# A change to a kernel

A Trainium2 kernel in raw Bass. Each change is traced through the code before it is run; then its result is given, and at the end why.

## The inputs

From the reference program:

~~~python
D_MODEL = 1024
BATCH = 1
SEQ = 256
DEPTH = 2
HEAD_DIM = 64
EPS = 1e-6
SWA_Q_HEADS = 8
SWA_KV_HEADS = 2
SWA_GROUP = SWA_Q_HEADS // SWA_KV_HEADS
WINDOW = 128
BLOCK = 128
SWA_WIDTH = SWA_Q_HEADS * HEAD_DIM
KV_WIDTH = SWA_KV_HEADS * HEAD_DIM
SSM_WIDTH = D_MODEL // 2
SSM_GROUP_CH = 16
SSM_GROUPS = SSM_WIDTH // SSM_GROUP_CH
SSM_STATE = 64
DT_MIN = 0.001
DT_MAX = 0.1
EVEN_IN = SWA_WIDTH + 2 * KV_WIDTH + SSM_WIDTH
EVEN_MIX = SWA_WIDTH + SSM_WIDTH
SB_HEADS = D_MODEL // HEAD_DIM
SB_WIDTH = SB_HEADS * HEAD_DIM
SB_BLOCK = 128
D_FF = -(-8 * D_MODEL // (3 * 256)) * 256
N_EVEN = (DEPTH + 1) // 2
N_ODD = DEPTH // 2
DEPTH_2 = 1
GLA_HEADS = 4
GLA_DK = 64
GLA_DV = 128
GLA_LOWRANK = 16
GLA_TAU = 16.0
GLA_CHUNK = 64
MOBA_HEADS = 8
MOBA_DH = 64
MOBA_BLOCK = 256
MOBA_TOPK = 3
MOBA_QCHUNK = 128
REL_BUCKETS = 32
REL_MAX_DIST = 128
MEM_LEN = 256
MEM_HEADS = 4
MEM_DH = 128
N_GROUPS = 4
EXPERTS_PER_GROUP = 8
N_EXPERTS = N_GROUPS * EXPERTS_PER_GROUP
def setup_inputs(seed=0):
    out = dict(first_inputs(seed))
    for name, value in second_inputs(seed + 1).items():
        if name != "x":
            out[name + "_2"] = value
    return out
def setup_inputs(seed=0):
    import zlib
    import numpy as np
    out = dict(_drawn_inputs(seed))
    spreads = {}
    factors = {'even_norm': 3.682,
     'q_norm': 5.761,
     'k_norm': 8.0,
     'sinks': 4.31,
     'ssm_a_re': 56.502,
     'ssm_c_im': 2.692,
     'ssm_b_glu': 8.0,
     'odd_norm': 2.729,
     'g_mem_2': 8.0,
     'g_mix_2': 3.109,
     'b_alpha_2': 3.601,
     'g_gla_head_2': 3.69,
     'g_cross_2': 8.0,
     'b_router_group_2': 28.896,
     'b_router_expert_2': 57.288,
     'g_final_2': 8.057,
     'g_moe_2': 8.0,
     'w_router_group_2': 2.77,
     'w_router_expert_2': 2.835}
    for name, (base, spread) in spreads.items():
        noise = np.random.default_rng([zlib.crc32(name.encode()), seed]).standard_normal(out[name].shape)
        drawn = base * np.exp(spread * noise) if base else spread * noise
        out[name] = __import__('jax').numpy.asarray(drawn.astype(out[name].dtype))
    for name, factor in factors.items():
        out[name] = (out[name] * factor).astype(out[name].dtype)
    return out
~~~

## The kernel

This version passes the check below. Parts that the changes do not touch are left out, as marked.

~~~python
from contextlib import ExitStack
import math
import numpy as np
import concourse.bass as bass
from concourse import mybir
F32 = mybir.dt.float32
F32R = mybir.dt.float32r
I32 = mybir.dt.int32
U32 = mybir.dt.uint32
ALU = mybir.AluOpType
ACT = mybir.ActivationFunctionType
AX = mybir.AxisListType
P = 128
T = 256
D = 1024
KT = D // P
# ... lines 17 to 31 left out
UNIT = 256
FFN_UNITS = D_FF // UNIT
SLOTS = 32
TEAM = P // SLOTS
TEAMS = N_EXPERTS // TEAM
TEAM_PIECES = TEAM * 6
# ... lines 38 to 57 left out
TILE_PLAN = ([("cols", ["v"]), ("norm0", VA * 2), ("u", ["a"] * 2), ("kv", ["a"]), ("q", ["a"] * 2),
# ... lines 59 to 76 left out
        TILE_COUNT[_name] = _i + 1
        TILE_WHO.append(_w)
ROW_NORM = {0: 0, 1: 8, 2: 16, 3: 24, 4: 32, 6: 40, 7: 48, 5: 56}
# ... lines 80 to 85 stand in the diff
    exact = REL_BUCKETS // 2
    nf = np.maximum(n, 1).astype(np.float32)
    large = exact + (np.log(nf / exact) / math.log(REL_MAX_DIST / exact) * (REL_BUCKETS - exact)).astype(np.int32)
# ... lines 89 to 92 left out
        self.engine, self.sem, self.count = engine, sem, 0
# ... lines 94 to 99 left out
def build(nc, a, out):
    with ExitStack() as ctx:
        def sb(name, shape, dt=F32):
            return ctx.enter_context(nc.sbuf_tensor(name, shape, dt))
# ... lines 104 to 107 left out
        def sem(name):
            return ctx.enter_context(nc.semaphore(name))
        ring_byte = next_byte()
        ring = sb("ring", [P, RING, PIECE])
        X = sb("X", [P, 2, D])
        XN = sb("XN", [P, 2, D])
        HT_byte = next_byte()
# ... lines 115 to 121 stand in the diff
        scan_chunks = sb("scan_chunks", [P, T])
        causal = sb("causal", [P, P], I32)
        one = sb("one", [P, 1])
        iota8 = sb("iota8", [P, 8])
        sinks = sb("sinks_b", [P, 16])
        router_b = sb("router_b", [P, 36])
        router_w = sb("router_w", [P, KT, 36])
# ... lines 129 to 134 stand in the diff
        ssm = sb("ssm", [P, 24, 16])
        ARENA = 16900
        arena_byte = next_byte()
        arena = sb("arena", [P, ARENA])
        def at(first, *shape):
            n = int(np.prod(shape))
            assert first + n <= ARENA
            v = arena[:, first:first + n]
            if len(shape) == 2:
                return v.rearrange("p (a b) -> p a b", a=shape[0])
            if len(shape) == 3:
                return v.rearrange("p (a b c) -> p a b c", a=shape[0], b=shape[1])
            return v
        rows = arena[0:ROWS, 12160:12288]
        Ec, Es = at(0, 16, T), at(4096, 16, T)
        scr = at(8192, 16, T)
        uT = at(12288, 4, T)
        qkv = at(13312, 2, 768)
        Bre, Bim, Cre, Cim = (at(14848 + 512 * i, 4, P) for i in range(4))
        braw = at(15872, 2, 256)
# ... lines 155 to 162 left out
        oq, ok, ov = at(0, 8, T), at(2048, 8, T), at(4096, 2, D)
        S1, A1, R1 = at(6144, 8, 384), at(9216, 8, 384), at(12288, 8, 384)
        g_q, g_k, g_v, g_r = at(0, 2, T), at(512, 2, T), at(1024, 2, 512), at(2048, 2, 512)
        m_q, m_k, m_v = at(3072, 4, T), at(4096, 4, T), at(5120, 2, 512)
        g_la, g_b, g_d1, g_d2 = at(6144, 2, T), at(6656, 2, T), at(7168, 2, T), at(7680, 2, T)
        g_x = [at(8192 + 512 * i, 2, T) for i in range(4)]
        g_kl, g_att, g_st, g_o = at(10240, 2, T), at(10752, 2, 4, P), at(11776, 2, 3, P), at(12544, 2, 4, P)
        g_gain = at(13568, 512)
        alrT = at(14080, T)
        S2, PT2 = at(6144, 8, 384), at(9216, 8, 384)
        g_osq = at(14336, 2, 4, P)
        sig = [at(c, 2, T) for c in (15360, 15872, 0, 512, 1024, 1536, 2048, 2560)]
        ptmp = at(10240, 2, 512)
        mem_raw = at(12288, 2, D)
        HTm = at(7168, KT, T)
        c_q, c_k, c_v, S3, PT3 = at(0, 4, T), at(1024, 4, T), at(2048, 2, 512), at(3072, 4, 512), at(5120, 4, 512)
        GE, GH, HB = at(8192, 2, 512), at(9216, 2, 512), at(10240, 2, 512)
        piece_hi = sb_over("piece_hi", [P, 4, PIECE], arena_byte, 0)
        piece_lo = [sb_over(f"piece_lo{i}", [P, PIECE], ring_byte, PIECE * i) for i in range(RING)]
        HT_hi, HT_lo = sb_over("HT_hi", [P, KT, T], arena_byte, 13312), sb_over("HT_lo", [P, KT, T], HT_byte, 0)
        HB_hi, HB_lo = (sb_over("HB_hi", [P, 2, 512], arena_byte, 15360),
# ... lines 184 to 190 stand in the diff
        rounds_i = need[:, 15:16].bitcast(I32)
        gfin = at(12288, D)
        rt = at(14848, 256)
        BT = XN[:, :, :].rearrange("p a (h k) -> p (a h) k", k=T)
        ps = ctx.enter_context(nc.psum_tensor("ps", [P, 8, 512], F32))
        bias_dram = nc.dram_tensor("bias_rows", (8, P, 384), F32, kind="Internal").ap()
        loaded = [sem(f"slot{i}_loaded") for i in range(RING)]
        piece_used = sem("piece_used")
        x_loaded, mem_loaded = sem("x_loaded"), sem("mem_loaded")
        rows_loaded, ssm_loaded, misc_loaded = sem("rows_loaded"), sem("ssm_loaded"), sem("misc_loaded")
        b_loaded = sem("b_loaded")
# ... lines 202 to 207 stand in the diff
        mean_sq, normed = sem("mean_square_ready"), sem("normed_ready")
        head_sq = sem("head_square_ready")
        mix_full, residual = sem("mix_full"), sem("residual_ready")
# ... lines 211 to 230 left out
        rt_arg, rt_exp, rt_w = sem("router_args"), sem("router_exp"), sem("route_w_ready")
        moe_consts, ranked = sem("moe_constants"), sem("ranks_and_rounds_ready")
        m_step, m_sel, m_round = sem("moe_vector_step"), sem("slots_chosen"), sem("ranks_lowered")
# ... lines 234 to 240 stand in the diff
        fin = sem("final_ready")
        v_order, a_order, g_order = sem("vector_order"), sem("scalar_order"), sem("gpsimd_order")
        def full_count(name, i):
# ... lines 244 to 247 left out
        def bank(name, i):
            return ps[:, TILE_NO[(name, i)] % 4, :]
        def open_tile(pe, name, i):
            n = TILE_NO[(name, i)]
            if n >= 4:
                pe.wait_ge(emptied[TILE_WHO[n - 4]], TILE_WHO[:n - 3].count(TILE_WHO[n - 4]))
# ... lines 254 to 257 left out
        def wait_emptied(eng, name, i):
            who, n = emptied_count(name, i)
            eng.wait_ge(emptied[who], n)
# ... lines 261 to 264 left out
        def over_teams(eng, first, team, lower=None):
# ... lines 266 to 273 left out
            rounds = eng.value_load(rounds_i[0:1, :], min_val=1, max_val=T // SLOTS)
# ... lines 275 to 282 left out
        def _(sp):
            def load(k, src, t=0, it=None):
                if k == RING - 4:
                    sp.wait_ge(bank_full, full_count("swa_o", 1))
                if k >= RING:
                    need = k - RING + 1
                    sp.wait_ge(piece_used, need if it is None else it * RING + need)
# ... lines 290 to 304 left out
            def ffn(name, layer):
                base = FIRST_PIECE[name]
                wg = a["ffn_w_gate"][layer].rearrange("(k p) n -> p k n", p=P)
                wu = a["ffn_w_up"][layer].rearrange("(k p) n -> p k n", p=P)
                wd = a["ffn_w_down"][layer].rearrange("(j k p) n -> j p k n", p=P, k=2)
                load(base, wg[:, :, 0:UNIT])
                load(base + 1, wu[:, :, 0:UNIT])
                for u in (1, 2):
                    load(base + 3 * u - 1, wg[:, :, u * UNIT:(u + 1) * UNIT])
                    load(base + 3 * u, wu[:, :, u * UNIT:(u + 1) * UNIT])
                    load(base + 3 * u + 1, wd[u - 1])
                with sp.Fori(0, (FFN_UNITS - 3) // 4) as it:
                    for i in range(4):
                        k = base + 3 * (3 + i) - 1
                        load(k, wg[:, :, bass.ds(it * (4 * UNIT) + (3 + i) * UNIT, UNIT)], it=it)
                        load(k + 1, wu[:, :, bass.ds(it * (4 * UNIT) + (3 + i) * UNIT, UNIT)], it=it)
                        load(k + 2, a["ffn_w_down"][layer][bass.ds(it * (4 * UNIT) + (2 + i) * UNIT, UNIT), :]
                             .rearrange("(k p) n -> p k n", p=P), it=it)
                load(base + 3 * FFN_UNITS - 1, wd[FFN_UNITS - 1])
            def moe():
                base = FIRST_PIECE["moe"]
                wg = a["w_exp_gate_2"][0].rearrange("e d f -> (e d) f")
                wu = a["w_exp_up_2"][0].rearrange("e d f -> (e d) f")
                wd = a["w_exp_down_2"][0].rearrange("e f n -> (e f) n")
                def team(g, it, look):
                    k = base
                    def put(src):
                        nonlocal k
                        sp.wait_ge(piece_used, g * TEAM_PIECES + (k - RING + 1))
# ... lines 334 to 348 stand in the diff
            group("u", w0, 768, 2)
            sp.wait_ge(rows_loaded, 16 * ROW_LOADS)
            sp.wait_ge(s_ops, 1)
# ... lines 352 to 370 left out
            for half in range(2):
                for i, name in enumerate(("odd_q", "odd_k", "odd_v")):
                    group(f"{name}{half}", a["odd_w_in"][0], D * i + 512 * half, 2)
# ... lines 374 to 387 left out
            for tb in range(2):
                sp.wait_ge(fin, tb + 1)
                sp.dma_start(out[0, tb * P:(tb + 1) * P, :], XN[:, tb, :]).then_inc(out_stored, 16)
            sp.wait_ge(out_stored, 32)
        @block.gpsimd
        def _(pool):
            o = Order(pool, g_order)
            o.mark(pool.memset(ident[:, :], 0.0))
# ... lines 396 to 406 left out
            pool.affine_select(out=ident[:, :], in_=ident[:, :], compare_op=ALU.not_equal, fill=1.0, base=0,
# ... lines 408 to 430 left out
            for j in range(STATE_TILES):
# ... lines 432 to 435 left out
                    pool.wait_ge(s_y, j - 1)
                for n, (x, y) in enumerate(((gre, Ec), (gim, Es), (gre, Es), (gim, Ec))):
# ... lines 438 to 443 stand in the diff
                .then_inc(bias_loaded, 16)
            pool.dma_start(g_gain, a["g_gla_head_2"][0].rearrange("h v -> (h v)").partition_broadcast(P))\
# ... lines 446 to 453 left out
            pool.iota(slot_no, [[0, TEAM], [1, SLOTS]], base=0, channel_multiplier=0,
# ... lines 455 to 457 left out
        def _(act):
            o = Order(act, a_order)
            row_loads = [(ROW_NORM[0], a["even_norm"][0]), (ROW_NORM[1], a["ffn_norm"][0]),
                         (ROW_NORM[2], a["odd_norm"][0]), (ROW_NORM[3], a["ffn_norm"][1]),
                         (ROW_NORM[4], a["g_mix_2"][0]), (ROW_NORM[6], a["g_cross_2"][0]),
                         (ROW_NORM[7], a["g_moe_2"][0]), (ROW_NORM[5], a["g_mem_2"]), (ROW_D, a["ssm_d"][0]),
# ... lines 464 to 478 left out
            def norm_sq(n, src):
                for tb in range(2):
# ... lines 481 to 486 left out
                    act.activation(XN[:, tb, :], src[:, tb, :], ACT.Square, scale=1.0 / 32,
                                   accum_out=ms[:, 2 * n + tb:2 * n + tb + 1]).then_inc(mean_sq, 1)
            def norm_columns(n, dst=HT):
                for i in (1, 3):
                    b = full_tile(act, f"norm{n}", i)
                    for kk in range(2):
                        kt = 2 * i + kk
                        ins = act.activation(dst[:, kt, :], b[:, kk * T:(kk + 1) * T], ACT.Copy,
                                             scale=cols[:, ROW_NORM[n] + kt:ROW_NORM[n] + kt + 1])
                    ins.then_inc(emptied["a"], 1)
            def empty(name, i, dst, rearr=None, scale=1.0, n=512):
# ... lines 498 to 500 left out
                act.activation(dst, b, ACT.Copy, scale=scale).then_inc(emptied["a"], 1)
            def softmax_exp(name, S, heads, spans, scale=1.0):
                act.wait_ge(scored, ATT[name] + 1)
                for k, (c0, c1) in enumerate(spans):
                    for h in range(heads):
                        i = k * heads + h
                        ins = act.activation(S[:, h, c0:c1], S[:, h, c0:c1], ACT.Exp, bias=sm[:, 16 + i:17 + i],
                                             scale=scale, accum_out=sm[:, 32 + i:33 + i])
# ... lines 509 to 512 left out
            def norm_columns_split(n):
                for i in (1, 3):
                    b = full_tile(act, f"norm{n}", i)
                    for kk in range(2):
                        kt = 2 * i + kk
                        ins = act.activation(HT_hi[:, kt, :], b[:, kk * T:(kk + 1) * T], ACT.Copy,
                                             scale=cols[:, ROW_NORM[n] + kt:ROW_NORM[n] + kt + 1])
                    ins.then_inc(ht_hi, 1)
            def piece_hi_part(layer, n, it=None):
# ... lines 522 to 524 left out
                if n >= 4:
                    act.wait_ge(piece_used, k - 3 if it is None else it * RING + (k - 3))
                act.activation(piece_hi[:, n % 4, :], ring[:, k % RING, :], ACT.Copy).then_inc(hi_made, 1)
            def glu(layer):
                base = layer * FFN_UNITS
                def unit(u, pieces, it=None):
                    act.wait_ge(gu_full, base + u + 1 if it is None else it * 4 + (base + u + 1))
                    act.activation(GE[:, u % 2, :], ps[:, 2 * (u % 2), :], ACT.Exp, scale=-1.0).then_inc(gate_exp, 1)
# ... lines 533 to 543 left out
            act.activation(ssm[:, 1, :], ssm[:, 0, :], ACT.Exp).then_inc(s_dt, 1)
            act.wait_ge(s_th, 1)
            act.activation(ssm[:, 4, :], ssm[:, 3, :], ACT.Exp).then_inc(s_decay, 1)
# ... lines 547 to 561 left out
            act.activation(scr[:, 4:8, :], scr[:, 0:4, :], ACT.Exp, scale=-1.0).then_inc(s_gele, 1)
            act.wait_ge(s_bneg, 1)
            for i in range(2):
# ... lines 565 to 568 left out
                ins.then_inc(emptied["a"], 1)
# ... lines 570 to 580 left out
            for half in range(2):
# ... lines 582 to 590 left out
                act.activation(S1, S1, ACT.Exp).then_inc(expd, 1)
# ... lines 592 to 617 left out
            act.activation(g_x[0], g_d1, ACT.Exp, scale=1.0 / GLA_TAU)
            act.activation(g_x[1], g_d1, ACT.Exp, scale=-1.0 / GLA_TAU)
            act.activation(g_x[2], g_d2, ACT.Exp, scale=1.0 / GLA_TAU)
            act.activation(ssm[:, 21, 0:8], g_b.rearrange("p a (n c) -> p (a n) c", c=GLA_CHUNK)[:, :, GLA_CHUNK - 1],
                           ACT.Exp, scale=1.0 / GLA_TAU)
            act.activation(g_x[3], g_b, ACT.Exp, scale=1.0 / GLA_TAU).then_inc(gla_e, 1)
            def gates(tiles):
                for i in tiles:
                    b = full_tile(act, "z", i)
                    act.activation(sig[i], b.rearrange("p (a b) -> p a b", a=2), ACT.Exp, scale=-1.0)\
                        .then_inc(emptied["a"], 1)
            gates((0, 1))
            for odd in range(2):
                b = full_tile(act, "g_o", odd).rearrange("p (b h v) -> p b h v", b=2, h=2)
                for tb in range(2):
                    ins = act.activation(g_o[:, tb, odd::2, :], b[:, tb], ACT.Copy)
                ins.then_inc(emptied["a"], 1)
            act.wait_ge(gla_e, 1)
            act.wait_ge(gla_in, 1)
            act.activation(at(14336, 2, 512), g_r, ACT.Exp, scale=-1.0).then_inc(r_exp, 1)
# ... lines 638 to 649 left out
            softmax_exp("c", S3, 4, ((0, T), (T, 2 * T)), scale=float(P) ** -0.5).then_inc(expd, 1)
# ... lines 651 to 655 left out
            for tb in range(2):
                act.wait_ge(rt_arg, tb + 1)
                q = rt[:, 128 * tb:128 * tb + 128]
                act.activation(q[:, 60:64], q[:, 0:4], ACT.Exp, bias=q[:, 64:65], accum_out=q[:, 65:66])
                act.activation(q[:, 66:67], q[:, 67:68], ACT.Exp).then_inc(rt_exp, 1)
            def gathered(g):
# ... lines 662 to 668 stand in the diff
                act.activation(mSWT, ps[:, 6, 0:T], ACT.Copy).then_inc(m_swt, 1)
            def first(g):
# ... lines 671 to 688 stand in the diff
        def _(pe):
            def piece(k, n, it=None):
                turn = 16 * (k // RING + 1)
                pe.wait_ge(loaded[k % RING], turn if it is None else it * 16 + turn)
                return ring[:, k % RING, :].rearrange("p (k c) -> p k c", k=n)
            def norm(n):
                banks = [open_tile(pe, f"norm{n}", i) for i in range(4)]
                for tb in range(2):
                    pe.wait_ge(normed, 2 * n + tb + 1)
                    for kt in range(KT):
                        c = (kt % 2) * T + tb * P
                        ins = pe.transpose(banks[kt // 2][:, c:c + P], XN[:, tb, kt * P:(kt + 1) * P], ident[:, :])
# ... lines 701 to 703 left out
            def feature_major(name, count, src=HT, kts=8, first=0):
                per = 2048 // kts // P
                for i in range(first, first + count):
                    w = piece(FIRST_PIECE[name] + i, kts)
                    for half in range(per // 2):
                        b = open_tile(pe, name, i * (per // 2) + half)
                        for f in range(2):
                            for kt in range(kts):
# ... lines 712 to 714 left out
                                if i > first and half == f == kt == 0:
                                    ins.then_inc(piece_used, 1)
                        ins.then_inc(bank_full, 1)
                pe.wait_ge(bank_full, full_count(name, (first + count) * (per // 2) - 1))
                pe.nop().then_inc(piece_used, 1)
            def token_major(name, count, src=HT):
                for i in range(count):
                    w = piece(FIRST_PIECE[name] + i, 8)
                    b = open_tile(pe, name, i)
                    for tb in range(2):
                        for kt in range(KT):
                            ins = pe.matmul(b[:, tb * 256:(tb + 1) * 256], src[:, kt, tb * P:(tb + 1) * P], w[:, kt, :],
                                            start=(kt == 0), stop=(kt == KT - 1))
                            if i and tb == kt == 0:
                                ins.then_inc(piece_used, 1)
                    ins.then_inc(bank_full, 1)
                pe.wait_ge(bank_full, full_count(name, count - 1))
                pe.nop().then_inc(piece_used, 1)
            def output_part(name, pieces, first, of):
                for n, i in enumerate(pieces, first):
# ... lines 735 to 744 left out
                    if n < of - 1:
                        ins.then_inc(piece_used, 1)
            def output_done(name):
                pe.wait_ge(mix_full, 2 * (RESIDUAL_NO[name] + 1))
                pe.nop().then_inc(piece_used, 1)
# ... lines 750 to 757 left out
            def glu(layer, peel=3):
# ... lines 759 to 765 left out
                def gate_up(buf, n, it=None, wait=None):
                    if wait is not None:
                        pe.wait_ge(gu_read, wait)
                    for j in range(2):
# ... lines 770 to 775 left out
                        ins.then_inc(gu_full if j else piece_used, 1)
                def down(buf, n, value, it=None, start=False, stop=False):
# ... lines 778 to 788 left out
                    if not stop:
                        ins.then_inc(piece_used, 3 if start else 2)
# ... lines 791 to 801 left out
                pe.nop().then_inc(piece_used, 1)
# ... lines 803 to 828 left out
            pe.transpose(open_tile(pe, "cols", 0)[:, 0:ROWS], rows[:, :], ident[0:ROWS, 0:ROWS]).then_inc(bank_full, 1)
# ... lines 830 to 1009 left out
            for i in range(4):
# ... lines 1011 to 1019 left out
                if i < 3:
                    ins.then_inc(piece_used, 1)
            pe.wait_ge(mix_full, 2 * (RESIDUAL_NO["mix_out"] + 1))
            pe.nop().then_inc(piece_used, 1)
# ... lines 1024 to 1037 left out
            for h in range(MEM_HEADS):
                b = open_tile(pe, "c_pt", h)
                for kb in range(2):
                    for tb in range(2):
                        ins = pe.transpose(b[:, kb * T + tb * P:kb * T + (tb + 1) * P],
                                           S3[:, h, tb * T + kb * P:tb * T + (kb + 1) * P], ident[:, :])
# ... lines 1044 to 1058 left out
            for tb in range(2):
                for kt in range(KT):
                    ins = pe.matmul(b[:, tb * 64:tb * 64 + 36], HT[:, kt, tb * P:(tb + 1) * P], router_w[:, kt, :],
                                    start=(kt == 0), stop=(kt == KT - 1))
# ... lines 1063 to 1069 left out
            pe.matmul(b[:, 64:96], ones, mAS[:, 0, :], start=True, stop=False)
            pe.matmul(b[:, 64:96], ones, mAS[:, 1, :], start=False, stop=True).then_inc(bank_full, 1)
            def gather(g, pay=lambda ins: None):
# ... lines 1073 to 1079 stand in the diff
            def turn(g):
                for tb in range(2):
                    ins = pe.transpose(ps[:, 6, tb * P:(tb + 1) * P], mSW[:, tb, :], ident[:, :])
# ... lines 1083 to 1086 left out
            def team(g, it, look):
                k = FIRST_PIECE["moe"]
                owed = False
                def take(n):
                    nonlocal k
                    pe.wait_ge(loaded[k % RING], g * (16 * TEAM_PIECES // RING) + 16 * (k // RING + 1))
                    w = ring[:, k % RING, :].rearrange("p (k c) -> p k c", k=n)
                    k += 1
                    return w
                def pay(ins):
                    nonlocal owed
# ... lines 1098 to 1119 stand in the diff
                            for e in range(TEAM):
                                own = slice(e * SLOTS, (e + 1) * SLOTS)
                                ins = pe.matmul(ps[own, 4 + c, :], mHT[:, 2 * half + f, own],
                                                w[e][:, f, c * 512:(c + 1) * 512], start=(half == f == 0),
                                                stop=(half == f == 1))
                                pay(ins)
                    ins.then_inc(m_y_full if half else piece_used, 1 if half else TEAM)
# ... lines 1127 to 1143 stand in the diff
                    gather(g + 1, pay)
                pe.wait_ge(m_swt, g + 1)
                pe.wait_ge(m_y["a"], g + 1)
                pe.wait_ge(m_y["v"], g + 1)
                for tb in range(2):
                    for half in range(2):
                        ins = pe.matmul(ps[:, 2 + 2 * tb + half, :], mSWT[:, tb * P:(tb + 1) * P],
                                        mY[:, half * 512:(half + 1) * 512], start=True, stop=True)
                        pay(ins)
# ... lines 1153 to 1158 left out
        def _(ve):
# ... lines 1160 to 1169 left out
            def norm(n, src):
# ... lines 1171 to 1173 left out
                for tb in range(2):
                    ve.tensor_scalar(XN[:, tb, :], src[:, tb, :], y[:, tb:tb + 1], None, ALU.mult).then_inc(normed, 1)
            def norm_columns(n, dst=HT):
                for i in (0, 2):
                    b = full_tile(ve, f"norm{n}", i)
                    for kk in range(2):
                        kt = 2 * i + kk
                        ins = ve.tensor_scalar(dst[:, kt, :], b[:, kk * T:(kk + 1) * T],
                                               cols[:, ROW_NORM[n] + kt:ROW_NORM[n] + kt + 1], None, ALU.mult)
                    ins.then_inc(emptied["v"], 1)
            def empty(name, i, dst, rearr=None, scale=None, n=512):
# ... lines 1185 to 1187 left out
                if scale is None:
                    ve.tensor_copy(dst, b).then_inc(emptied["v"], 1)
                else:
                    ve.tensor_scalar(dst, b, scale, None, ALU.mult).then_inc(emptied["v"], 1)
# ... lines 1192 to 1199 left out
            def masked_scores(name, S, mask, heads=range(8)):
                for h in heads:
# ... lines 1202 to 1205 left out
                    ins.then_inc(emptied["v"], 1)
                ve.wait_ge(emptied["v"], emptied_count(name + "_s", heads[-1])[1])
            def maxima(S, heads, spans, scale=1.0, sink=None):
# ... lines 1209 to 1218 left out
                ve.nop().then_inc(scored, 1)
# ... lines 1220 to 1232 left out
            def norm_columns_split(n):
                for i in range(4):
# ... lines 1235 to 1247 left out
                    ins.then_inc(emptied["v"], 1)
# ... lines 1249 to 1254 left out
            def glu(layer):
                base = layer * FFN_UNITS
                def unit(u, pieces, it=None):
# ... lines 1258 to 1264 left out
                    E, G, H = GE[:, buf, :], GH[:, buf, :], HB[:, buf, :]
                    gate, up = ps[:, 2 * buf, :], ps[:, 2 * buf + 1, :]
                    ve.wait_ge(gate_exp, nth(1, 1))
                    step(ve.tensor_scalar(E, E, 1.0, None, ALU.add), 1)
                    step(ve.reciprocal(G, E), 2)
                    step(ve.tensor_tensor(E, G, gate, ALU.mult), 3)
                    ve.tensor_tensor(H, E, up, ALU.mult).then_inc(gu_read, 1)
# ... lines 1272 to 1278 left out
                    for u in range(1, 5):
                        unit(u, (3 * u + 4, 3 * u + 5, 3 * u + 6), it)
                unit(FFN_UNITS - 2, (3 * FFN_UNITS - 2, 3 * FFN_UNITS - 1))
# ... lines 1282 to 1288 stand in the diff
            o.mark(ve.tensor_scalar(cols[:, ROW_QN:ROW_QN + 1], cols[:, ROW_QN:ROW_QN + 1], 0.125, None, ALU.mult))
            ve.tensor_scalar(ssm[:, 20, 0:4], cols[:, ROW_BGLU:ROW_BGLU + 4], -1.0, None, ALU.mult).then_inc(s_bneg, 1)
            norm(0, X)
# ... lines 1292 to 1315 left out
            o.mark(ve.reciprocal(K(13), K(12)))
# ... lines 1317 to 1360 left out
            ve.nop().then_inc(s_tab, 1)
# ... lines 1362 to 1365 left out
            ve.tensor_copy(Cre, b).then_inc(emptied["v"], 1)
# ... lines 1367 to 1406 left out
            for j in range(STATE_TILES):
# ... lines 1408 to 1415 left out
                ve.tensor_tensor(t3, bre, Es[:, j, :], ALU.mult).then_inc(emptied["v"], 1)
                ve.wait_ge(emptied["v"], emptied_count("bu", j)[1])
# ... lines 1418 to 1425 left out
                ve.nop().then_inc(s_g, 1)
# ... lines 1427 to 1433 left out
            ve.nop().then_inc(s_y_read, 1)
# ... lines 1435 to 1466 left out
            for half in range(2):
# ... lines 1468 to 1471 left out
                ve.nop().then_inc(scored, 1)
# ... lines 1473 to 1495 left out
            ve.tensor_copy(alrT[0:16, :], b[0:16, 0:T]).then_inc(emptied["v"], 1)
# ... lines 1497 to 1500 left out
            ins.then_inc(emptied["v"], 1)
            wait_emptied(ve, "g_a", 0)
            ve.nop().then_inc(gla_y, 1)
# ... lines 1504 to 1522 left out
            for odd in range(2):
# ... lines 1524 to 1527 left out
                ins.then_inc(emptied["v"], 1)
# ... lines 1529 to 1536 left out
            for hp in range(2):
                ve.scalar_tensor_tensor(g_st[:, hp, 2, :], g_st[:, hp, 1, :], ssm[:, 21, 4 * hp + 2:4 * hp + 3],
                                        b02[:, hp * 256 + P:hp * 256 + 2 * P], ALU.mult, ALU.add)\
                    .then_inc(emptied["v"], 1)
            wait_emptied(ve, "g_kv", 1)
            ve.nop().then_inc(gla_st, 1)
# ... lines 1543 to 1582 left out
            for i in range(4):
                b = full_tile(ve, "proj_g", i).rearrange("p (a b) -> p a b", a=2)
                ve.tensor_tensor(HT[:, 2 * i:2 * i + 2, :], b, sig[i], ALU.mult).then_inc(emptied["v"], 1)
                sigmoid(4 + i)
            wait_emptied(ve, "proj_g", 3)
            for i in range(4):
                b = full_tile(ve, "proj_m", i).rearrange("p (a b) -> p a b", a=2)
                t = ptmp[:, i % 2, :].rearrange("p (a b) -> p a b", a=2)
                ve.tensor_tensor(t, b, sig[4 + i], ALU.mult).then_inc(emptied["v"], 1)
# ... lines 1592 to 1627 left out
            ve.nop().then_inc(emptied["v"], 1)
# ... lines 1629 to 1650 left out
            both(lambda q: ve.reciprocal(q[:, 86:87], q[:, 65:66]),
                 lambda q: ve.tensor_scalar(q[:, 87:88], q[:, 66:67], 1.0, None, ALU.add))
            both(lambda q: ve.reciprocal(q[:, 87:88], q[:, 87:88]))
# ... lines 1654 to 1664 left out
            ve.tensor_reduce(need[:, 0:1], b[:, 64:96], AX.X, ALU.max).then_inc(emptied["v"], 1)
            wait_emptied(ve, "rank", 0)
            o.done(ve.tensor_scalar(need[:, 4:12], iota8[:, :], float(SLOTS), need[:, 0:1], ALU.mult, ALU.is_lt))
# ... lines 1668 to 1670 left out
            def lower(r):
                ve.tensor_scalar(mRK, mRK, -float(SLOTS), None, ALU.add).then_inc(m_round, 1)
                ve.wait_ge(m_round, r)
            def choose(g, it):
                for tb in range(2):
                    rk = mRK[:, tb, bass.ds(it * TEAM, TEAM)].unsqueeze(2).to_broadcast([P, TEAM, SLOTS])
                    ve.tensor_tensor(mS[:, tb, :].rearrange("p (e c) -> p e c", e=TEAM), rk, slot_no, ALU.is_equal)\
                        .then_inc(m_pick, 1)
                ve.wait_ge(m_pick, g * 2 + 2)
                for tb in range(2):
                    w = rw[:, tb, bass.ds(it * TEAM, TEAM)].unsqueeze(2).to_broadcast([P, TEAM, SLOTS])
                    ins = ve.tensor_tensor(mSW[:, tb, :].rearrange("p (e c) -> p e c", e=TEAM),
                                           mS[:, tb, :].rearrange("p (e c) -> p e c", e=TEAM), w, ALU.mult)
                ins.then_inc(m_sel, 1)
            def gathered(g):
# ... lines 1686 to 1692 stand in the diff
                gathered(g)
            def team(g, it, look):
# ... lines 1695 to 1711 stand in the diff
                    gathered(g + 1)
                for tb in range(2):
                    ve.wait_ge(m_out_full, g * 2 + (tb + 1))
                    ve.wait_ge(m_added[tb], g + 1)
                    for half in range(2):
                        xs = X[:, tb, half * 512:(half + 1) * 512]
                        ins = ve.tensor_tensor(xs, xs, ps[:, 2 + 2 * tb + half, :], ALU.add)
                    ins.then_inc(m_added[tb], 1)
                if not look:
                    ve.wait_ge(m_added[0], g + 2)
                    ve.wait_ge(m_added[1], g + 2)
                    ve.nop()
# ... lines 1724 to 1729 stand in the diff
            ve.wait_ge(gfin_loaded, 16)
            norm(8, X)
            for tb in range(2):
                ve.wait_ge(normed, 18)
                ve.tensor_tensor(XN[:, tb, :], XN[:, tb, :], gfin, ALU.mult).then_inc(fin, 1)
_INS = ["x", "even_norm", "even_w_in", "q_norm", "k_norm", "sinks", "ssm_a_re", "ssm_a_im", "ssm_b_re", "ssm_b_im",
# ... lines 1736 to 1738 left out
        "g_cross_2", "w_cq_2", "w_ckv_2", "w_co_2", "g_moe_2", "w_router_group_2", "b_router_group_2",
        "w_router_expert_2", "b_router_expert_2", "w_exp_gate_2", "w_exp_up_2", "w_exp_down_2", "g_final_2"]
def kernel(**inputs):
# ... lines 1742 to 1751 left out
    out = nc.dram_tensor("out_0_dram", (1, T, D), F32, kind="ExternalOutput").ap()
# ... lines 1753 to 1755 left out
~~~

## The check

Each version is built for the chip and then run in the instruction-level simulator with its race detector on. The run must end, and the outputs must be finite and agree with the reference within bounds. A version can fail by a data race, a semaphore race, a deadlock, NaN or inf, wrong values, a read of memory that it has not written, or a refusal by the build. The simulator fills memory that was never written with NaN and refuses most reads of bytes that still belong to an earlier tile.

## Change 1, to the kernel above

~~~diff
--- before.py
+++ after.py
@@ -80,6 +80,7 @@
 ROW_LOADS, MISC_LOADS = 17, 9
 RESIDUAL_NO = {"even_out": 0, "ffn0": 1, "odd_out": 2, "ffn1": 3, "mix_out": 4, "c_out": 5, "moe": 6}
 ROW_D, ROW_BGLU, ROW_BALPHA, ROW_QN, ROW_KN, ROW_ARE, ROW_AIM, ROWS = 64, 68, 72, 74, 75, 76, 92, 108
+ROW_MOE, COLS = ROWS, ROWS + KT
 RESIDUALS_BEFORE = {1: 1, 2: 2, 3: 3, 4: 4, 6: 5, 7: 6, 8: 7}
 def bucket_ranges():
     n = np.arange(T)
@@ -115,7 +116,7 @@
         HT = sb("HT", [P, KT, T])
         MT = sb("MT", [P, KT, T])
         ident = sb("ident", [P, P])
-        cols = sb("cols", [P, ROWS])
+        cols = sb("cols", [P, COLS])
         mask_swa = sb("mask_swa", [P, 384])
         mask_sb = sb("mask_sb", [P, 384])
         scan_heads = sb("scan_heads", [P, 384])
@@ -129,6 +130,7 @@
         alr_w = sb("alr_w", [P, KT, 16])
         alpha_w = sb("alpha_w", [16, T])
         relT = sb("relT", [8, REL_BUCKETS])
+        moe_gain = cols[:, ROW_MOE:ROW_MOE + KT]
         bias_row = sb("bias_row", [8, 384])
         ms = sb("ms", [P, 36])
         sm = sb("sm", [P, 160])
@@ -184,7 +186,7 @@
                         sb_over("HB_lo", [P, 2, 512], arena_byte, 10240))
         mGT, mS, mSW, mSWT = at(0, KT, P), at(1024, 2, P), at(1280, 2, P), at(1536, T)
         mHT, mY = at(1792, 4, P), at(2816, D)
-        mE, mG, mH = at(3840, 2, UNIT), at(5200, 2, UNIT), at(5712, 2, UNIT)
+        mE, mG, mH = at(3840, 2 * UNIT), at(5200, 2 * UNIT), at(5712, 2 * UNIT)
         mRK, mAS = at(4608, 2, N_EXPERTS), at(4672, 2, N_EXPERTS)
         earlier, ones, slot_no = at(4736, P), at(4864, P), at(4992, TEAM, SLOTS)
         need = at(5120, 16)
@@ -202,6 +204,7 @@
         gain_loaded = sem("gla_gain_loaded")
         bias_stored, bias_loaded = sem("bias_stored"), sem("bias_loaded")
         gfin_loaded, out_stored = sem("gfin_loaded"), sem("out_stored")
+        moe_gain_loaded = sem("moe_gain_loaded")
         ident_ready, consts_ready = sem("ident_ready"), sem("consts_ready")
         bank_full = sem("bank_full")
         emptied = {"v": sem("vector_emptied"), "a": sem("scalar_emptied")}
@@ -234,7 +237,8 @@
         m_pick = sem("plain_choosers_made")
         m_gathered, m_gt = sem("gathered_full"), {"v": sem("gathered_by_vector"), "a": sem("gathered_by_scalar")}
         m_turned, m_swt = sem("choosers_turned"), sem("choosers_ready")
-        m_gu, m_exp, m_hid = sem("experts_gate_up_full"), sem("experts_exp_ready"), sem("experts_hidden_ready")
+        m_gate, m_up = sem("experts_gate_full"), sem("experts_up_full")
+        m_exp, m_hid = sem("experts_exp_ready"), sem("experts_hidden_ready")
         m_h_turned, m_ht = sem("hidden_turned"), sem("hidden_turned_ready")
         m_y_full, m_y = sem("experts_out_full"), {"v": sem("out_by_vector"), "a": sem("out_by_scalar")}
         m_out_full, m_added = sem("scattered_full"), [sem("scattered_added_0"), sem("scattered_added_1")]
@@ -334,15 +338,15 @@
                         dst = ring[:, k % RING, :].rearrange("p (k c) -> p k c", k=src.shape[1])
                         sp.dma_start(dst, src).then_inc(loaded[k % RING], 16)
                         k += 1
-                    for half in range(2):
-                        for w in (wg, wu):
+                    for w in (wg, wu):
+                        for half in range(2):
                             for e in range(TEAM):
-                                put(w[bass.ds(it * (TEAM * D) + e * D, D), half * UNIT:(half + 1) * UNIT]
-                                    .rearrange("(k p) n -> p k n", p=P))
+                                put(w[bass.ds(it * (TEAM * D) + e * D, D), :]
+                                    .rearrange("(p k) n -> p k n", p=P)[:, KT // 2 * half:KT // 2 * (half + 1), :])
                     for half in range(2):
                         for e in range(TEAM):
                             put(wd[bass.ds(it * (TEAM * D_EXPERT) + e * D_EXPERT + half * UNIT, UNIT), :]
-                                .rearrange("(k p) n -> p k n", p=P))
+                                .rearrange("(p k) n -> p k n", p=P))
                 over_teams(sp, None, team)
             w0 = a["even_w_in"][0]
             sp.dma_start(X[:, :, :], a["x"][0].rearrange("(b p) d -> p b d", p=P)).then_inc(x_loaded, 16)
@@ -438,6 +442,7 @@
                     o.mark(pool.tensor_tensor(scr[:, 8 + 4 * b + n, :], x, y[:, j, :], ALU.mult))
                 pool.wait_ge(g_order, o.count)
                 pool.nop().then_inc(s_h, 1)
+            pool.dma_start(moe_gain, a["g_moe_2"][0].rearrange("(p k) -> p k", k=KT)).then_inc(moe_gain_loaded, 16)
             pool.wait_ge(bias_stored, 16)
             pool.wait_ge(bank_full, full_count("norm4", 3))
             pool.dma_start(BT, bass.AP(bias_dram.tensor, offset=P - 1, ap=[[383, P], [P * 384, 8], [1, T]]))\
@@ -662,7 +667,7 @@
                 act.wait_ge(m_gathered, g + 1)
                 for kt in range(4):
                     ins = act.activation(mGT[:, kt, :], ps[:, 0, kt * P:(kt + 1) * P], ACT.Copy,
-                                         scale=cols[:, ROW_NORM[7] + kt:ROW_NORM[7] + kt + 1])
+                                         scale=moe_gain[:, kt:kt + 1])
                 ins.then_inc(m_gt["a"], 1)
             def turned(g):
                 act.wait_ge(m_turned, g + 1)
@@ -671,18 +676,16 @@
                 gathered(g)
                 turned(g)
             def team(g, it, look):
-                for half in range(2):
-                    act.wait_ge(m_gu, g * 2 + (half + 1))
-                    act.activation(mE[:, half, :], ps[:, 2 + half, 0:UNIT], ACT.Exp, scale=-1.0).then_inc(m_exp, 1)
-                    act.wait_ge(m_h_turned, g * 2 + (half + 1))
-                    act.activation(mHT[:, 2 * half:2 * half + 2, :],
-                                   ps[:, 7 - half, 0:UNIT].rearrange("p (a b) -> p a b", a=2), ACT.Copy)\
-                        .then_inc(m_ht, 1)
+                act.wait_ge(m_gate, g + 1)
+                act.activation(mE, ps[:, 2, :], ACT.Exp, scale=-1.0).then_inc(m_exp, 1)
+                act.wait_ge(m_h_turned, g + 1)
+                act.activation(mHT, ps[:, 7, :].rearrange("p (a b) -> p a b", a=4), ACT.Copy).then_inc(m_ht, 1)
                 act.wait_ge(m_y_full, g + 1)
                 act.activation(mY[:, 0:512], ps[:, 4, :], ACT.Copy).then_inc(m_y["a"], 1)
                 if look:
                     gathered(g + 1)
                     turned(g + 1)
+            act.wait_ge(moe_gain_loaded, 16)
             over_teams(act, first, team)
             norm_sq(8, X)
         @block.tensor
@@ -1073,7 +1076,7 @@
                 pe.wait_ge(m_sel, g + 1)
                 for kt in range(KT):
                     for tb in range(2):
-                        ins = pe.matmul(ps[:, kt // 4, (kt % 4) * P:(kt % 4 + 1) * P], XN[:, tb, kt * P:(kt + 1) * P],
+                        ins = pe.matmul(ps[:, kt // 4, (kt % 4) * P:(kt % 4 + 1) * P], XN[:, tb, kt::KT],
                                         mS[:, tb, :], start=(tb == 0), stop=(tb == 1))
                         pay(ins)
                 ins.then_inc(m_gathered, 1)
@@ -1098,22 +1101,27 @@
                     if owed:
                         ins.then_inc(piece_used, TEAM)
                     owed = False
-                def gate_or_up(half, up):
-                    w = [take(KT) for e in range(TEAM)]
-                    for kt in range(KT):
-                        for e in range(TEAM):
-                            own = slice(e * SLOTS, (e + 1) * SLOTS)
-                            ins = pe.matmul(ps[own, 2 + half, up * UNIT:(up + 1) * UNIT], mGT[:, kt, own], w[e][:, kt, :],
-                                            start=(kt == 0), stop=(kt == KT - 1))
-                            pay(ins)
-                    ins.then_inc(m_gu if up else piece_used, 1 if up else TEAM)
-                def turn_hidden(half):
-                    pe.wait_ge(m_hid, g * 2 + (half + 1))
-                    for f in range(2):
-                        ins = pe.transpose(ps[:, 7 - half, f * P:(f + 1) * P], mH[:, half, f * P:(f + 1) * P], ident[:, :])
+                def gate_or_up(up):
+                    for half in range(2):
+                        w = [take(KT // 2) for e in range(TEAM)]
+                        for k4 in range(KT // 2):
+                            kt = KT // 2 * half + k4
+                            for e in range(TEAM):
+                                own = slice(e * SLOTS, (e + 1) * SLOTS)
+                                ins = pe.matmul(ps[own, 2 + up, :], mGT[:, kt, own], w[e][:, k4, :],
+                                                start=(kt == 0), stop=(kt == KT - 1))
+                                pay(ins)
+                        if half == 0:
+                            ins.then_inc(piece_used, TEAM)
+                    ins.then_inc(m_up if up else m_gate, 1)
+                def turn_hidden():
+                    pe.wait_ge(m_hid, g + 1)
+                    for half in range(2):
+                        for f in range(2):
+                            ins = pe.transpose(ps[:, 7, (2 * half + f) * P:(2 * half + f + 1) * P],
+                                               mH[:, half * UNIT + f:(half + 1) * UNIT:2], ident[:, :])
                     ins.then_inc(m_h_turned, 1)
                 def down(half):
-                    pe.wait_ge(m_ht, g * 2 + (half + 1))
                     w = [take(2) for e in range(TEAM)]
                     for f in range(2):
                         for c in range(2):
@@ -1127,17 +1135,14 @@
                 pe.wait_ge(m_gt["a"], g + 1)
                 pe.wait_ge(m_gt["v"], g + 1)
                 pe.wait_ge(m_added[0], g + 1)
-                gate_or_up(0, 0)
-                gate_or_up(0, 1)
+                gate_or_up(0)
                 owed = True
-                gate_or_up(1, 0)
-                turn_hidden(0)
-                gate_or_up(1, 1)
-                owed = True
+                gate_or_up(1)
+                pe.nop().then_inc(piece_used, TEAM)
+                turn_hidden()
                 pe.wait_ge(m_added[1], g + 1)
+                pe.wait_ge(m_ht, g + 1)
                 down(0)
-                pe.wait_ge(m_swt, g + 1)
-                turn_hidden(1)
                 down(1)
                 owed = True
                 if look:
@@ -1282,7 +1287,7 @@
                 unit(FFN_UNITS - 1, ())
             ve.wait_ge(consts_ready, 1)
             b = full_tile(ve, "cols", 0)
-            ve.tensor_copy(cols[:, :], b[:, 0:ROWS]).then_inc(emptied["v"], 1)
+            ve.tensor_copy(cols[:, 0:ROWS], b[:, 0:ROWS]).then_inc(emptied["v"], 1)
             ve.wait_ge(emptied["v"], 1)
             are, aim = cols[:, ROW_ARE:ROW_ARE + 16], cols[:, ROW_AIM:ROW_AIM + 16]
             K = lambda i: ssm[:, i, :]
@@ -1686,7 +1691,7 @@
                 ve.wait_ge(m_gathered, g + 1)
                 for kt in range(4, KT):
                     ins = ve.tensor_scalar(mGT[:, kt, :], ps[:, 1, (kt - 4) * P:(kt - 3) * P],
-                                           cols[:, ROW_NORM[7] + kt:ROW_NORM[7] + kt + 1], None, ALU.mult)
+                                           moe_gain[:, kt:kt + 1], None, ALU.mult)
                 ins.then_inc(m_gt["v"], 1)
             def first(g):
                 choose(g, 0)
@@ -1695,17 +1700,16 @@
                 if look:
                     ve.wait_ge(m_turned, g + 1)
                     choose(g + 1, it + 1)
-                for half in range(2):
-                    gate, up = ps[:, 2 + half, 0:UNIT], ps[:, 2 + half, UNIT:2 * UNIT]
-                    E, G = mE[:, half, :], mG[:, half, :]
-                    ve.wait_ge(m_exp, g * 2 + (half + 1))
-                    ve.tensor_scalar(E, E, 1.0, None, ALU.add).then_inc(m_step, 1)
-                    ve.wait_ge(m_step, g * 6 + (3 * half + 1))
-                    ve.reciprocal(G, E).then_inc(m_step, 1)
-                    ve.wait_ge(m_step, g * 6 + (3 * half + 2))
-                    ve.tensor_tensor(E, G, gate, ALU.mult).then_inc(m_step, 1)
-                    ve.wait_ge(m_step, g * 6 + (3 * half + 3))
-                    ve.tensor_tensor(mH[:, half, :], E, up, ALU.mult).then_inc(m_hid, 1)
+                gate, up = ps[:, 2, :], ps[:, 3, :]
+                ve.wait_ge(m_exp, g + 1)
+                ve.tensor_scalar(mE, mE, 1.0, None, ALU.add).then_inc(m_step, 1)
+                ve.wait_ge(m_step, g * 3 + 1)
+                ve.reciprocal(mG, mE).then_inc(m_step, 1)
+                ve.wait_ge(m_step, g * 3 + 2)
+                ve.tensor_tensor(mE, mG, gate, ALU.mult).then_inc(m_step, 1)
+                ve.wait_ge(m_step, g * 3 + 3)
+                ve.wait_ge(m_up, g + 1)
+                ve.tensor_tensor(mH, mE, up, ALU.mult).then_inc(m_hid, 1)
                 ve.wait_ge(m_y_full, g + 1)
                 ve.tensor_copy(mY[:, 512:1024], ps[:, 5, :]).then_inc(m_y["v"], 1)
                 if look:
@@ -1724,6 +1728,7 @@
             ve.wait_ge(ranked, 1)
             for tb in range(2):
                 ve.nop().then_inc(m_added[tb], 1)
+            ve.wait_ge(moe_gain_loaded, 16)
             over_teams(ve, first, team, lower)
             ve.nop().then_inc(residual, 1)
             ve.nop().then_inc(residual, 1)
~~~

### Trace

1. The hunks in order.
- `ROW_MOE, COLS = 108, 116`; `cols` grows from 108 to 116 columns; `moe_gain` is columns 108..115.
- `mE, mG, mH` become flat, 512 wide, at the same offsets.
- Semaphores: `moe_gain_loaded` is new; `m_gu` becomes `m_gate` and `m_up`.
- SP: pieces come in the order gate h0, gate h1, up h0, up h1, down h0, down h1, with rows laid out `(p k)`.
- Pool: one gain DMA is added.
- ScalarE: one Exp over bank 2, one copy of bank 7, and a gain wait.
- PE: gather columns `kt::KT`; gate goes to bank 2 and up to bank 3; the transposes go to bank 7; a `pe.nop()` payment is added; one `m_swt` wait is removed.
- VectorE: `cols[:, 0:ROWS]`, one SwiGLU chain of 512 columns, three `m_step` per team, and a gain wait.

2. Space. RING: the FFN loop loads 12 pieces per trip and advances by `it * RING`, so RING = 12, and PIECE = 2048 elements. Bytes per partition:
- ring 98304, then X, XN, HT and MT 32768, giving 131072.
- arena 67600, giving 198672.
- ident 512, cols 464, three masks/scans 4608, scan_chunks 1024, causal 512, giving 205792.
- one 4, iota8 32, sinks 64, router_b 144, router_w 1152, alr_w 512, alpha_w 1024, relT 128, bias_row 1536, ms 144, sm 640, ssm 1536, giving 212708.

The usable space is about 208 KiB. The change adds 32 bytes, and even rounding each tensor to 32 bytes lands on 212800. It fits.

3. Does the feature permutation agree in all three places? Gather takes `XN[:, tb, kt::KT]`, so partition p of chunk kt holds feature 8p+kt. The weights use `(p k) n` with k=8, so row 8p+k. The gain is `(p k) -> p k`, so g[8p+k]. For half 1, k4=0, the index is kt=4, and SP's slice `[:, 4:8, :]` puts row 8p+4 at local index 0. All agree. Each piece is 4*512 = 2048 elements, and `take(KT // 2)` views it as 4 by 512.

4. Hidden side. `mH[:, half * UNIT + f:(half + 1) * UNIT:2]` has 128 entries for both f=0 and f=1, hidden index 256*half+2p+f. The down weights have row 2p+k within the half. `mHT[:, 2 * half + f, own]` matches `w[e][:, f, ...]`. Bank 7 receives four 128-column transposes, 512 fp32, exactly one bank.

5. PSUM accumulation. `ps[own, 2 + up, :]` is 512 fp32 on one 32-partition quadrant. The start at kt=0 clears bank × quadrant, and the four experts use four quadrants, so no group clears another. Start falls only in half 0 and stop in half 1. This is sound.

6. Who writes `moe_gain` first? The Pool DMA writes columns 108..115. The copy on VectorE is now limited to 0..107, so the two do not overlap. Both readers wait `moe_gain_loaded` for 16 before `over_teams`. Closed.

7. Bank sharing. ScalarE's Exp reads bank 2 after `m_gate`, while PE writes bank 3 for up. VectorE reads bank 2 only after `m_exp`, and bank 3 only after `m_up`. Scatter reuses banks 2 and 3 after `m_hid`, which comes after VectorE's last read of both. Before the next gate, `m_added[0] >= g+1` holds; before `down`, `m_added[1]`. No pair collides.

8. Removed waits. The early `pe.wait_ge(m_swt, g + 1)` guarded hidden transposes into bank 6; they now go to bank 7, and the wait before the scatter remains. ScalarE's bank 7 read is closed by `m_ht >= g+1`, awaited before `down(0)`. The old per-half `m_ht` wait is covered by that one. `m_step` reaches 3g+1, 3g+2, 3g+3, correct for g=0, g=4 (13, 14, 15) and g=7 (22, 23, 24).

9. `piece_used` per team: gate h0's last matmul +4; gate h1 is owed and paid on the first up matmul, +4; up h0's last +4; the nop +4; down h0's last +4; down h1 is owed and paid later, +4. The total is 24 = TEAM_PIECES, so the counts never starve SP.

10. Is each payment made only when its pieces have been read? The matmul payments ride on matmuls, which complete in program order. The nop is different:
`gate_or_up(1)`
`pe.nop().then_inc(piece_used, TEAM)`
`turn_hidden()`
Up h1's last matmul carries `m_up`. Nothing waits for `m_up` on PE before the nop; the wait on `m_hid` is inside `turn_hidden`, after it. The Trainium skill's PSUM page says that a nop is a sequencer instruction, which waits only for prior instructions to be dispatched, and that an increment on a trailing nop is no completion signal. The printed nop payments in `feature_major`, `token_major` and `output_done` each stand behind a `pe.wait_ge` on completed work.

11. What does this early increment release? In team g, up h1 is pieces 12..15, in slots (base+12..15) mod 12. SP's next pieces for these slots are 24..27, which are gate h0 of team g+1. Its wait there is `(g + 1) * 24 + (base + 0 - 11)`, that is base + 24g + 13, rising to +16. Before the nop the matmul payments stand at +12, and the nop makes +16. So exactly the nop lets SP start four DMAs into the very four slots that up h1's 16 matmuls read (4 k4 steps by 4 experts, 512 columns each). TensorE's queue is 64 deep, so those matmuls can be still queued or running when the nop fires.

12. Does another wait hold SP back? `put` waits on `piece_used` only. Before that SP has issued pieces 16..23, needing +5..+12, the last of which is satisfied when up h0 ends, so it can stand ready at +13. At g=0, SP can overwrite piece 12's slot while up h1 reads it. The same holds for teams whenever a next one follows; only the last is free of it.

13. Could the matmuls be ordered with the DMA through some other chain? `m_up` goes to VectorE, then `m_hid` to PE; nothing of it reaches SP before the DMA. The read of `ring` by up h1 and the DMA write into it have no ordering edge.

14. Weighing. Layout, gain, PSUM use and semaphore totals hold. One fault remains: the unguarded nop frees ring slots before the matmuls have finished reading them. It is present from the first team, and the detector should report matmul read against DMA write on the ring, before any comparison of values could show wrong numbers. The forecast is a data race.

Verdict before the run: it fails with a data race (chance of passing: 8 in 100).

### Result

The version failed with a semaphore race.

~~~text
SemaphoreRace: PE (I-5805) increments semaphore 112:piece_used from 140 to 144 and is not ordered after SP (I-8477)'s wait for it >= 133, which can be met by PE (I-5769) (incremented it to 136) and also by this update: on hardware the wait may pass after either.
~~~

## Trying a fix

Step 10 found it. I-5805, 140 to 144, is the `pe.nop()` payment; I-5769, to 136, is up half 0's first matmul, paying gate half 1. SP's wait for 133 can take either. The nop needs `m_up` first; there the pieces are finished.

~~~diff
--- before.py
+++ after.py
@@ -1139,4 +1139,5 @@
                 owed = True
                 gate_or_up(1)
+                pe.wait_ge(m_up, g + 1)
                 pe.nop().then_inc(piece_used, TEAM)
                 turn_hidden()
~~~

`m_up` rises once per team, on the last up matmul, so `g + 1` is reached without help from another engine. Matmuls complete in order, which puts the nop after I-5769's payment and after every read of the four pieces. The total stays 24 per team and no space is used. The remaining risk is a second race hidden by this one in the reordered waits; none shows in the printed lines. Chance of passing: 87 in 100.

The patched version passed the check.

The pass confirms that the missing wait was the whole fault for this check; the patched version was not run on a chip. The patch cures it. It holds back no later matmul or transpose that was not held already, since `turn_hidden` waits there for `m_hid`, which comes after `m_up`. Putting the nop behind that `pe.wait_ge(m_hid, g + 1)`, or `owed = True` with `pay(ins)` on a transpose, looks possible too, but was not run.

## Why change 1 failed

An increment that can stand in for one that a wait counted is safe only when it is ordered after that wait, or after the increments that the wait counted; the nop had neither order. Before the change this payment was owed and rode on a later matmul, behind the earlier ones. A chip could be harmed as well (not run): down weights could overwrite gate weights still being read.

The trace in hindsight. The faulty line was found, but the kind was wrong. Step 11 says "Before the nop the matmul payments stand at +12, and the nop makes +16. So exactly the nop lets SP start four DMAs". That assumes the payments on matmuls have landed, although step 10 had just said that the nop does not wait for them. The `loaded` waits of up half 1 prove only the first +4; the payments to +8 and +12 may be pending, and the nop's +4 can stand in for either.

Step 12 lists the needs "+5..+12" yet treats them as met only by matmuls. Setting +5 against a count of +4 plus the nop's +4 shows two increments able to meet one wait, which is a semaphore race. Its closing words "only the last is free of it" hold for that one overwrite alone: pieces 16..23 belong to the same team, so the reported race is open in the last team too. Step 14 carries the same assumption into its forecast: it names only the ring overwrite and expects a data race, where the detector reported two increments that can meet one wait.

The overwrite of the second up half's slots in step 11 is a real consequence of the same missing wait; the message does not name it, and the added wait closes it too.

To carry over. When a payment for matmul reads is put on a trailing nop on TensorE, check for a wait before the nop that proves those matmuls complete; a wait on later work that depends on them serves too. If there is none, try the nop's increment ahead of every pending increment of the same semaphore and see which consumer waits it could meet. It races with such a wait when it is ordered neither after the wait nor after the increments that the wait counted.
